# A change to a kernel

A Trainium2 kernel in raw Bass. Each change is traced through the code before it is run; then its result is given, and at the end why.

## The inputs

From the reference program:

~~~python
D_MODEL = 1024
BATCH = 1
SEQ = 512
DEPTH = 2
N_A_LAYERS = DEPTH // 2
N_B_LAYERS = DEPTH - N_A_LAYERS
EPS = 1e-6
A_HEADS = 8
A_DK = 128
A_DV = 256
A_QK_W = A_HEADS * A_DK
A_V_W = A_HEADS * A_DV
A_CONV_CH = 2 * A_QK_W + A_V_W
A_IN_W = A_CONV_CH + A_V_W + 2 * A_HEADS
CONV_W = 4
CHUNK = 64
B_Q_HEADS = 32
B_KV_HEADS = 4
B_GROUP = B_Q_HEADS // B_KV_HEADS
B_HD = 64
B_W = B_Q_HEADS * B_HD
B_KV_W = B_KV_HEADS * B_HD
WINDOW = 128
BLOCK = 128
N_BUCKETS = 32
MAX_DIST = 128
N_MIXERS = 2
POOL_WINDOWS = (2, 4, 8, 16)
N_POOL_GROUPS = len(POOL_WINDOWS)
POOL_GROUP_DIM = D_MODEL // N_POOL_GROUPS
CONV_KERNEL = 31
D_FF = ((8 * D_MODEL // 3 + 255) // 256) * 256
RMS_EPS = 1e-6
LN_EPS = 1e-5
FFN_RESIDUAL_WEIGHT = 0.5
N_POOL_LAYERS = len(range(0, DEPTH, N_MIXERS))
N_CONV_LAYERS = len(range(1, DEPTH, N_MIXERS))
_drawn_inputs = setup_inputs
def setup_inputs(seed=0):
    out = dict(first_inputs(seed))
    for name, value in second_inputs(seed + 1).items():
        if name != "x":
            out[name + "_2"] = value
    return out
def setup_inputs(seed=0):
    import zlib
    import numpy as np
    out = dict(_drawn_inputs(seed))
    spreads = {}
    factors = {'a_norm': 2.756,
     'a_o_gain': 4.891,
     'kv_norm': 8.0,
     'k_gain': 8.0,
     'b_norm': 8.0,
     'b_q_gain': 8.0,
     'b_sinks': 64.0,
     'pool_b_2': 200.0,
     'conv_b_pw1_2': 200.0,
     'conv_b_dw_2': 200.0,
     'conv_ln_b_2': 200.0,
     'conv_b_pw2_2': 200.0,
     'norm_g_2': 8.0,
     'ffn_w_in_2': 4.272,
     'ffn_w_out_2': 4.262,
     'pool_w_2': 2.956,
     'pool_scale_2': 32.184,
     'conv_w_pw1_2': 35.339,
     'conv_w_dw_2': 35.662,
     'conv_ln_g_2': 64.0,
     'conv_w_pw2_2': 26.998}
    for name, (base, spread) in spreads.items():
        noise = np.random.default_rng([zlib.crc32(name.encode()), seed]).standard_normal(out[name].shape)
        drawn = base * np.exp(spread * noise) if base else spread * noise
        out[name] = __import__('jax').numpy.asarray(drawn.astype(out[name].dtype))
    for name, factor in factors.items():
        out[name] = (out[name] * factor).astype(out[name].dtype)
    return out
~~~

## The kernel

This version passes the check below. Parts that the changes do not touch are left out, as marked.

~~~python
import math
from contextlib import ExitStack
import numpy as np
import concourse.bass as bass
from concourse import mybir
F32 = mybir.dt.float32
F32R = mybir.dt.float32r
ACT = mybir.ActivationFunctionType
ALU = mybir.AluOpType
P = 128
D = 1024
T = 512
KC = D // P
# ... lines 14 to 40 left out
T_B = T_KV + 2
# ... lines 42 to 69 left out
        self.sem, self.names = sem, names
# ... lines 71 to 82 left out
    def before(self, eng, name, i=0):
# ... lines 84 to 107 left out
def build(nc, x, a_norm, a_w_in, a_conv, a_A_log, a_dt_bias, a_o_gain, a_w_out, kv_norm, w_kv,
# ... lines 109 to 112 left out
    with ctx:
        def sb(name, shape, dt=F32, into=ctx):
            return into.enter_context(nc.sbuf_tensor(name, shape, dt))
        def sem(name):
            return ctx.enter_context(nc.semaphore(name))
# ... lines 118 to 127 left out
        ones = sb("ones", [P, P])
# ... lines 129 to 144 left out
        with ExitStack() as s:
            n_sq = sb("n_sq", [P, 2, T], into=s)
            n_sum = sb("n_sum", [P, T], into=s)
# ... lines 148 to 216 left out
            sb("below_out", [P, NORM_COLS], into=s)
            y_tok = sb("y_tok", [P, TC, D], into=s)
        rel_scratch = nc.dram_tensor("rel_scratch", [B_HEADS, 3 * P], F32, kind="Internal").ap()
        rel_band = bass.AP(tensor=rel_scratch.tensor, offset=0, ap=[[3 * P, B_HEADS], [1, P], [1, 2 * P]])
        ps = ctx.enter_context(nc.psum_tensor("ps", [P, 8, T], F32))
        raw_loaded = [sem("raw_loaded0"), sem("raw_loaded1")]
        hi_done = sem("hi_done")
        lo_done = sem("lo_done")
        chunk_done = sem("chunk_done")
        in_free = sem("in_free")
        out_free = sem("out_free")
        pair_ready = sem("pair_ready")
        a_hi_ready = sem("a_hi_ready")
        conv_pad = sem("conv_pad")
        norm_out = sem("norm_out")
        sq_ready, sum_ready, stat_ready = sem("sq_ready"), sem("sum_ready"), sem("stat_ready")
        root_ready, inv_ready, wide_ready, bcast_ready, rstd_ready = (
            sem("root_ready"), sem("inv_ready"), sem("wide_ready"), sem("bcast_ready"), sem("rstd_ready"))
        hf_ready, h_hi_ready, h_ready = sem("hf_ready"), sem("h_hi_ready"), sem("h_ready")
        x_loaded, rows_clear, rows_loaded, small_loaded = (
            sem("x_loaded"), sem("rows_clear"), sem("rows_loaded"), sem("small_loaded"))
        consts, cols_ready, x_ready = sem("consts"), sem("cols_ready"), sem("x_ready")
        setup_pe, rel_ready, rel_stored = sem("setup_pe"), sem("rel_ready"), sem("rel_stored")
        rel_chain = sem("rel_chain")
# ... lines 241 to 246 stand in the diff
            c = PARAMS[name] + k
            return cols[:, c:c + 1]
        def cols256(w, c):
            return w[:, c].rearrange("(k p) n -> p k n", p=P)
        def rows256(w, r):
            return w[r, :].rearrange("(k p) n -> p k n", p=P)
        def load(sp, t, src, i=None, period=0):
            sp.wait_ge(lo_done, at(lambda u: u - 2 + SPLIT_CREDIT + 1, t, i, period))
            n = 1024 if len(src.shape) == 3 and src.shape[1] == 2 else 256
            dst = w_raw[:, t % 2].rearrange("p (k n) -> p k n", n=n)
            sp.dma_start(dst, src).then_inc(raw_loaded[t % 2], 16)
        def round_tile(act, t, i=None, period=0):
            act.wait_ge(raw_loaded[t % 2], at(lambda u: 16 * (u // 2 + 1), t, i, period))
            if t >= 2 or i is not None:
                act.wait_ge(chunk_done, at(lambda u: chunks_before(u - 1) + CHUNK_CREDIT, t, i, period))
            nc.scalar.activation(w_hi[:, t % 2], w_raw[:, t % 2], ACT.Copy).then_inc(hi_done, 1)
        def split_tile(dve, t, i=None, period=0):
            dve.wait_ge(hi_done, at(lambda u: u + 1, t, i, period))
            nc.vector.tensor_tensor(w_lo[:, t % 2], w_raw[:, t % 2], w_hi[:, t % 2].bitcast(F32),
                                    ALU.subtract).then_inc(lo_done, 1)
        def arriving(pe, h_from, wh, wl, banks):
            for k in range(KC):
                pe.wait_ge(h_ready, h_from + k + 1)
                for c in range(2):
                    w, dst = slice(k * 256 + c * P, k * 256 + c * P + P), ps[:, banks[c]]
# ... lines 272 to 283 left out
        def pe_tile(pe, t, i=None, period=0, h_from=None, all_free=False):
# ... lines 285 to 287 left out
            if kind == "I":
# ... lines 289 to 293 left out
                for c in range(2):
                    terms = []
                    for k in range(KC):
                        w = slice(k * 256 + c * P, k * 256 + c * P + P)
                        terms.append((wh[:, w], wl[:, w], h_hi[:, k], h_lo[:, k]))
                    products(ps[:, bank + c], terms).then_inc(chunk_done, 1)
            else:
# ... lines 301 to 305 left out
                for n in range(8):
                    pe.wait_ge(out_free, at(out_before, t, i, period) + (n - 4 + OUT_CREDIT + 1))
                    terms = []
                    for k in range(2):
                        if kind == "O":
                            w = slice(k * D + n * P, k * D + n * P + P)
                            terms.append((wh[:, w], wl[:, w], a_hi[:, buf, k], a_lo[:, buf, k]))
                        else:
                            g = n // 2
                            w = slice((2 * g + k) * 256 + (n % 2) * P, (2 * g + k) * 256 + (n % 2) * P + P)
                            terms.append((wh[:, w], wl[:, w], h_hi[:, 2 * g + k], h_lo[:, 2 * g + k]))
                    products(ps[:, 4 + n % 4], terms).then_inc(chunk_done, 1)
        def add_chunks(dve, t, ns, i=None, period=0, scale=1.0, bias=None):
            for n in ns:
                dve.wait_ge(chunk_done, at(chunks_before, t, i, period) + (n + 1 + CHUNK_CREDIT))
                src = ps[:, 4 + n % 4]
                if bias is not None:
                    ins = nc.vector.scalar_tensor_tensor(xT[:, n], src, col(bias, n), xT[:, n], ALU.add, ALU.add)
                else:
                    ins = nc.vector.scalar_tensor_tensor(xT[:, n], src, scale, xT[:, n], ALU.mult, ALU.add)
# ... lines 326 to 330 left out
        def in_all_free(eng, t, i=None, period=0):
            eng.wait_ge(in_free, at(in_before, t, i, period) + IN_CREDIT)
        def out_all_free(eng, t, i=None, period=0):
            eng.wait_ge(out_free, at(out_before, t, i, period) + OUT_CREDIT)
        def act_squares(act, m, ready, src=None):
            for n in range(KC):
                ready(act, n)
                if n >= 2:
                    act.wait_ge(sum_ready, 7 * m + n - 1)
                elif m and n == 1:
                    act.wait_ge(stat_ready, m)
                elif m:
                    act.wait_ge(sum_ready, 7 * m)
                nc.scalar.activation(n_sq[:, n % 2], (xT if src is None else src)[:, n], ACT.Square).then_inc(sq_ready, 1)
        def pool_sums(pool, m):
            for n in range(KC - 1):
                pool.wait_ge(sq_ready, 8 * m + n + 1)
                if n:
                    pool.wait_ge(sum_ready, 7 * m + n)
                elif m:
                    pool.wait_ge(stat_ready, m)
                if n == 0:
                    ins = nc.gpsimd.tensor_copy(n_sum[:], n_sq[:, 0])
                else:
                    ins = nc.gpsimd.tensor_tensor(n_sum[:], n_sum[:], n_sq[:, n % 2], ALU.add)
# ... lines 356 to 367 stand in the diff
                ins = nc.tensor.matmul(ps[:, 7, c * P:c * P + P], n_rb[:, c * P:c * P + P], ident[:],
                                       start=True, stop=True)
            ins.then_inc(bcast_ready, 1)
        def act_root(act, m, e=0):
            nc.scalar.activation(table_junk[:], eps[:, 0:1], ACT.Sqrt).then_inc(junk_ready, 1)
            act.wait_ge(stat_ready, m + 1)
            if m:
# ... lines 375 to 381 stand in the diff
            nc.vector.reciprocal(tok[:, 4:8], tok[:, 0:4]).then_inc(inv_ready, 1)
            dve.wait_ge(inv_ready, m + 1)
            nc.vector.tensor_copy(n_rb[:].rearrange("p (c q) -> p c q", q=P),
                                  tok[:, 4:8].rearrange("p (c o) -> p c o", o=1).to_broadcast([P, TC, P])
                                  ).then_inc(wide_ready, 1)
            dve.wait_ge(bcast_ready, m + 1)
            if copied:
                nc.vector.tensor_copy(n_rstd[:], ps[:, 7]).then_inc(rstd_ready, 1)
                dve.wait_ge(rstd_ready, COPIED.index(m) + 1)
        def dve_h(dve, m, q, gain, prev_tile=None):
            rstd = n_rstd[:] if m in COPIED else ps[:, 7]
            if prev_tile is not None:
                wait_chunk(dve, prev_tile, 1)
            for n in range(KC + 1):
                if n < KC:
                    if n >= 2:
                        dve.wait_ge(h_ready, 8 * q + n - 1)
                    nc.vector.scalar_tensor_tensor(n_h[:, n % 2], xT[:, n], col(*gain(n)), rstd,
                                                   ALU.mult, ALU.mult).then_inc(hf_ready, 1)
                if n >= 1:
                    dve.wait_ge(h_hi_ready, 8 * q + n)
                    nc.vector.tensor_tensor(h_lo[:, n - 1], n_h[:, (n - 1) % 2],
                                            h_hi[:, n - 1].bitcast(F32), ALU.subtract).then_inc(h_ready, 1)
        def act_h(act, q):
# ... lines 406 to 427 left out
                     + [f"os{a}" for a in heads] + [f"or{a}" for a in heads])
        a_act = Marks(sem("a_act"), [f"sq{c}" for c in range(4)] + ["rq", "rk"]
                      + [f"eg{a}" for a in heads] + [f"d{a}" for a in heads]
                      + [f"Tc{l}{a}" for l in range(LEVELS - 1) for a in heads]
                      + [f"nw{a}" for a in heads] + [f"vn{c}{a}" for c in range(TC) for a in heads]
                      + [f"os{a}{d}" for a in heads for d in range(2)] + [f"or{a}" for a in heads]
                      + [f"z{c}" for c in range(4)])
        a_dve = Marks(sem("a_dve"), [f"gw{a}" for a in heads] + [f"bw{a}" for a in heads]
                      + ["rinv"] + [f"rw{c}" for c in range(4)]
                      + [f"msk{a}" for a in heads] + [f"nrm{c}" for c in range(4)]
                      + [f"{x}{a}" for a in heads for x in ("db", "lt", "qk", "qd", "u0", "u1")]
                      + [f"{x}{a}" for a in heads for x in ("kb", "kd")]
                      + [x for l in lv for x in ([f"P{l}{a}" for a in heads]
                         + ([f"vb{l - 1}{a}" for a in heads] if l < 3 else []) + [f"U{l}{a}" for a in heads])]
                      + [f"S{c}{a}" for c in range(TC - 1) for a in heads]
                      + ["orinv0", "orw0", "orinv1", "orw1"]
                      + [x for a in heads for x in (f"oc{a}", f"og{a}0", f"og{a}1")]
                      + [f"gt{a}{d}" for a in heads for d in range(2)])
        QKV = range(8)
        n_act = Marks(sem("n_act"), [f"silu{c}" for c in QKV])
        n_dve = Marks(sem("n_dve"), [f"cv{c + u}{j}" for c in QKV[::2] for j in range(TAPS) for u in range(2)])
        def a_tile_at(k, i):
            if isinstance(i, int) and i == A_PAIRS - 1 and k >= 6:
                return T_KV - 8 + k, None, 0
# ... lines 452 to 462 stand in the diff
                                          ident[0:16, 0:16])
            gates_pe.done("ab", ins)
        def pe_cumulate(pe):
            gates_dve.wait(pe, "g")
            g = gate["g"][:].rearrange("p c h -> p (c h)")
            gates_pe.done("cum", nc.tensor.matmul(ps[:, 6, 0:32], tri[:], g, start=True, stop=True))
            gates_pe.done("total", nc.tensor.matmul(ps[:, 6, 32:64], ones[:], g, start=True, stop=True))
        def act_gates(act):
            g = gate
            gates_pe.wait(act, "abT")
            gates_act.done("abc", nc.scalar.activation(masked[0:16, 0], ps[0:16, 6], ACT.Copy))
            gates_pe.wait(act, "ab")
            abp = ps[:, 7, 0:64].rearrange("p (c j) -> p c j", j=16)
            gates_act.done("beta", nc.scalar.activation(g["beta"][:], abp[:, :, 0:8], ACT.Sigmoid))
            gates_dve.wait(act, "z")
            gates_act.done("abs", nc.scalar.activation(g["t1"][:], g["t0"][:], ACT.Abs))
            gates_act.wait(act, "abs")
            gates_act.done("exp", nc.scalar.activation(g["t1"][:], g["t1"][:], ACT.Exp, scale=-1.0))
            gates_dve.wait(act, "u")
            gates_act.done("ln", nc.scalar.activation(g["t2"][:], g["u"][:], ACT.Ln))
            act.wait_ge(small_loaded, SMALL)
            gates_act.done("alog", nc.scalar.activation(a_neg[:], a_log[:], ACT.Exp))
        def act_decays(act):
            g = gate
# ... lines 487 to 492 left out
        def dve_gates(dve):
# ... lines 494 to 499 left out
            gates_dve.done("z", v.tensor_tensor(g["t0"][:], abp[:, :, 8:16], wide(a_dt), ALU.add))
# ... lines 501 to 503 left out
            gates_dve.done("u", v.tensor_scalar(g["u"][:], g["t1"][:], 1.0, None, ALU.add))
            gates_dve.wait(dve, "u")
            gates_dve.done("um1", v.tensor_scalar(g["t0"][:], g["u"][:], -1.0, None, ALU.add))
# ... lines 507 to 513 left out
            gates_dve.done("l2", v.tensor_tensor(g["t1"][:], g["t1"][:], g["t2"][:], ALU.add))
            gates_dve.wait(dve, "l2")
            gates_dve.done("sp", v.tensor_tensor(g["t1"][:], g["t1"][:], g["t3"][:], ALU.add))
# ... lines 517 to 519 left out
        def dve_decays(dve):
# ... lines 521 to 526 left out
            gates_dve.done("neg", v.tensor_tensor(g["t3"][:], tot, g["neg_cum"][:], ALU.add))
# ... lines 528 to 533 left out
        def pe_filler(pe, tiles, i=None, period=0, h_from=None):
            def parts():
                for u in tiles:
                    pe.wait_ge(lo_done, at(lambda w: w + 1 + SPLIT_CREDIT, u, i, period))
                    wh, wl = w_hi[:, u % 2], w_lo[:, u % 2]
                    if h_from is not None and u == tiles[0]:
                        pe.wait_ge(in_free, in_before(u) + IN_CREDIT)
                        arriving(pe, h_from, wh, wl, (0, 1))
                        for _ in range(2 * KC):
                            yield
                        continue
                    for c in range(2):
                        pe.wait_ge(in_free, at(in_before, u, i, period) + (c - 1 + IN_CREDIT))
                        for k in range(KC):
                            w, dst = slice(k * 256 + c * P, k * 256 + c * P + P), ps[:, c]
                            nc.tensor.matmul(dst, wh[:, w], h_hi[:, k], start=k == 0, stop=False)
                            nc.tensor.matmul(dst, wh[:, w], h_lo[:, k], start=False, stop=False)
                            ins = nc.tensor.matmul(dst, wl[:, w], h_hi[:, k], start=False, stop=k == KC - 1)
                            if k == KC - 1:
                                ins.then_inc(chunk_done, 1)
                            yield
            left = parts()
            def emit(n=None):
                while n is None or n > 0:
                    if next(left, left) is left:
                        break
                    n = None if n is None else n - 1
            return emit
        def halves(ap, l, u):
            return ap.rearrange("p (n u h) -> p n u h", u=2, h=1 << l)[:, :, u]
# ... lines 564 to 571 stand in the diff
            mm, tr = nc.tensor.matmul, nc.tensor.transpose
            v = lambda t, a, c: t[:, a, c * P:c * P + P]
            pb = lambda b, c: ps[:, b, c * P:c * P + P]
            k0, r, period = a_tile_at(0, i)
            fill = pe_filler(pe, range(k0, k0 + (2 if last_pair(i) else 6)), r, period)
            fill(4)
            out_all_free(pe, *a_tile_at(0, i))
            for c in range(4):
                a_act.wait(pe, f"sq{c}", i)
                for q in range(TC):
                    ins = mm(ps[:, 6, 4 * c + q:4 * c + q + 1], square[:, c, q * P:q * P + P], ones[:, 0:1],
                             start=True, stop=True)
                a_pe.done(f"ss{c}", ins)
            for a in heads:
                a_dve.wait(pe, f"gw{a}", i)
                for c in range(TC):
                    ins = mm(pb(4 + a, c), v(g_wide, a, c), tri[:], start=True, stop=True)
                a_pe.done(f"gb{a}", ins)
            for a in heads:
                a_dve.wait(pe, f"bw{a}", i)
                for c in range(TC):
                    ins = mm(pb(2 + a, c), v(b_wide, a, c), ident[:], start=True, stop=True)
                a_pe.done(f"bb{a}", ins)
            fill(2)
            for c in range(4):
# ... lines 597 to 605 left out
            fill(2)
# ... lines 607 to 616 left out
            fill(2)
# ... lines 618 to 622 left out
            fill(2)
            for l in range(LEVELS):
                if l:
# ... lines 626 to 641 left out
                    fill(3)
# ... lines 643 to 648 left out
                    fill(2)
                if l < LEVELS - 1:
# ... lines 651 to 655 left out
                    fill(2)
# ... lines 657 to 661 left out
            for c in range(TC):
# ... lines 663 to 671 left out
                fill(2)
# ... lines 673 to 686 left out
                fill(2)
            fill(4)
            for a in heads:
                for q in range(TC):
                    for d in range(2):
                        a_act.wait(pe, f"os{a}{d}", i)
                        ins = mm(ps[:, 4, 4 * a + q:4 * a + q + 1], square[:, 2 * a + d, q * P:q * P + P],
                                 ones[:, 0:1], start=d == 0, stop=d == 1)
                a_pe.done(f"os{a}", ins)
            fill(8)
            for a in heads:
                a_dve.wait(pe, f"orw{a}", i)
                a_act.wait(pe, "or1", i)
                for q in range(TC):
                    ins = mm(pb(4 + a, q), square[:, 2 * a, q * P:q * P + P], ident[:], start=True, stop=True)
                a_pe.done(f"or{a}", ins)
            fill()
            for k in (6, 7):
                pe_tile(pe, *a_tile_at(k, i))
        def act_take_q(act, c, i):
            if isinstance(i, int) and i < 0:
                wait_chunk(act, c // 2, c % 2)
            else:
                t, r, period = a_tile_at(2 + c // 2, i)
                wait_chunk(act, t, c % 2, r, period)
            if c >= 2:
                n_dve.wait(act, f"cv{c - 2}{TAPS - 1}", i)
            elif not isinstance(i, int):
                n_dve.before(act, f"cv{c + 6}{TAPS - 1}", i)
            nc.scalar.activation(conv_in[:, c % 2, TAPS - 1:], ps[:, c % 2], ACT.Copy).then_inc(in_free, 1)
        def act_silu(act, c, i):
            n_dve.wait(act, f"cv{c}{TAPS - 1}", i)
            n_act.done(f"silu{c}", nc.scalar.activation(qkv[:, c], qkv[:, c], ACT.Silu))
# ... lines 720 to 728 stand in the diff
            act_take_q(act, 3, -1)
            round_tile(act, 3)
            act_silu(act, 0, -1)
            act_silu(act, 1, -1)
            act_take_q(act, 4, -1)
            act_take_q(act, 5, -1)
            round_tile(act, 4)
            act_silu(act, 2, -1)
            act_silu(act, 3, -1)
            act_take_q(act, 6, -1)
            act_take_q(act, 7, -1)
            for c in range(4, 8):
                act_silu(act, c, -1)
        def act_a(act, i):
            fn = nc.scalar.activation
            last = last_pair(i)
            def take_z(c):
                t, r, period = a_tile_at(c // 2, i)
                wait_chunk(act, t, c % 2, r, period)
                fn(z_gate[:, c], ps[:, c % 2], ACT.Copy).then_inc(in_free, 1)
            def take(c):
                if not last:
                    act_take_q(act, c, i)
            def rounded(k):
# ... lines 753 to 837 left out
            buf = pairs_before(t) % 2
            for d in range(2):
                dve.wait_ge(a_hi_ready, at(lambda u: 2 * pairs_before(u), t, i, period) + (d + 1))
                ins = nc.vector.tensor_tensor(a_lo[:, buf, d], src[:, d], a_hi[:, buf, d].bitcast(F32), ALU.subtract)
            ins.then_inc(pair_ready, 1)
        def dve_tap(dve, c, j, i, n=None):
            v = nc.vector
            if j == 0:
                if n is None:
                    t, r, period = a_tile_at(2 + c // 2, i)
                else:
                    t, r, period = c // 2, None, 0
                dve.wait_ge(in_free, at(in_before, t, r, period) + (2 + IN_CREDIT))
            w = (0, 8)[c == 2] if c < 4 else 16 + c - 4
            step = 2 if c < 4 else 4
            for u in range(2):
                src = conv_in[:, u, j:j + T]
                row = PARAMS["a_conv"] + j * 32 + w + u
                tap = cols[:, row:row + 1] if n is not None else cols[:, bass.ds(i * step + (row + step), 1)]
                dst = qkv[:, c + u]
                if j == 0:
                    ins = v.tensor_scalar(dst, src, tap, None, ALU.mult)
                else:
                    n_dve.wait(dve, f"cv{c + u}{j - 1}", i)
                    ins = v.scalar_tensor_tensor(dst, src, tap, dst, ALU.mult, ALU.add)
# ... lines 863 to 872 stand in the diff
                if c < 4:
                    split_tile(dve, 3 + c // 2)
        def dve_a(dve, i):
            v = nc.vector
            last = last_pair(i)
            def convolved(c):
                if not last:
                    for j in range(TAPS):
                        dve_tap(dve, c, j, i)
            def split(k):
                if not last or k <= 1:
                    split_tile(dve, *a_tile_at(k, i))
                elif k in (2, 3):
                    split_tile(dve, T_KV - 4 + k)
            a_pe.before(dve, "o31", i)
            for name, wide in (("g", g_wide), ("beta", b_wide)):
                for a in heads:
                    a_dve.done(f"{name[0]}w{a}", v.tensor_copy(
                        by_chunk(wide[:, a]), gate_col(name, i, a).to_broadcast([P, TC, P])))
            split(1)
            a_act.wait(dve, "rk", i)
            a_act.wait(dve, "rq", i)
            a_dve.done("rinv", v.reciprocal(tok[:, 0:16], tok[:, 0:16]))
            a_dve.wait(dve, "rinv", i)
# ... lines 897 to 902 left out
            for a in heads:
                a_act.wait(dve, f"eg{a}", i)
                a_dve.done(f"msk{a}", v.tensor_tensor(by_chunk(masked[:, a]), by_chunk(ps[:, 4 + a]), mask4, ALU.add))
# ... lines 906 to 949 left out
            for c in range(TC - 1):
                for a in heads:
# ... lines 952 to 954 left out
                    else:
                        decayed = gate["last"][:, c, bass.ds(i * 2 + a, 1)]
                        ins = v.scalar_tensor_tensor(state[:, a], state[:, a], decayed, ps[:, 4 + a, A_DV:], ALU.mult, ALU.add)
# ... lines 958 to 960 left out
            for a in heads:
                a_act.wait(dve, f"or{a}", i)
                s = slice(4 * a, 4 * a + 4)
# ... lines 964 to 992 left out
            if last:
                split_tile(dve, T_KV)
            else:
                split_tile(dve, 4 + NA, i, NA)
            add_chunks(dve, t + 1, range(0, 8), r, period)
        NB = 2 * len("IIO")
# ... lines 999 to 1007 left out
        b_dve = Marks(sem("b_dve"), [f"{x}{pp}" for pp in range(2) for x in
                      [y for step in ("T0", "T1", "N0", "T2", "N1", "D1", "T3", "N2", "D2", "N3", "D3")
                         for y in {"T": [f"sk{step[1]}", f"add{step[1]}", f"top{step[1]}", f"neg{step[1]}", f"sd{step[1]}"],
# ... lines 1011 to 1070 left out
        def dve_kv(dve):
# ... lines 1072 to 1074 left out
            split_tile(dve, T_KV + 1)
# ... lines 1076 to 1094 left out
            split_tile(dve, T_B)
# ... lines 1096 to 1116 left out
        def pe_b(pe, j, pp):
# ... lines 1118 to 1120 left out
            fill = (lambda n: None) if last else pe_filler(pe, (T_B + 2 + 3 * pp, T_B + 3 + 3 * pp), j, NB)
            def scores(b):
# ... lines 1123 to 1128 left out
                else:
                    b_dve.wait(pe, f"add{b - 1}{pp}", j)
# ... lines 1131 to 1165 left out
            fill(4)
            scores(1)
            fill(4)
            turn(0)
            scores(2)
            fill(4)
# ... lines 1172 to 1174 left out
            fill(4)
# ... lines 1176 to 1179 left out
            fill(3)
# ... lines 1181 to 1183 left out
            fill(2)
            turn(3)
            fill(3)
            values(3)
            fill(8)
            fill(0)
# ... lines 1190 to 1259 left out
        def dve_b(dve, j, pp):
# ... lines 1261 to 1266 left out
            def tops(b):
# ... lines 1268 to 1272 left out
                for hh in range(4):
                    o = (hh // 2) * 256
                    ins = v.tensor_tensor_reduce(
                        out=probs[:, b % 2, hh, 0:w], in0=ps[:, 2 + hh % 2, o:o + w],
                        in1=bias_cur[:, pp, hh, 0:w], scale=1.0, scalar=-3.0e38, op0=ALU.add, op1=ALU.max,
                        accum_out=r["max"][:, hh:hh + 1])
                m(f"add{b}", ins)
                own(f"add{b}")
# ... lines 1281 to 1284 left out
            def norms(b):
                w, r = width(b), {k: x[:, b % 2] for k, x in small.items()}
                b_act.wait(dve, f"se{b}{pp}", j)
                m(f"dn{b}", v.tensor_tensor(r["den"], r["sum"], r["sinke"], ALU.add))
# ... lines 1289 to 1298 left out
            split_tile(dve, t + 1, j, NB)
# ... lines 1300 to 1313 left out
            if not last:
                split_tile(dve, t + 2, j, NB)
# ... lines 1316 to 1323 left out
            if not last:
                split_tile(dve, t + 3, j, NB)
            add_chunks(dve, t_out, range(2, 8), i, NB)
        def pe_b_first(pe):
# ... lines 1328 to 1330 left out
            fill = pe_filler(pe, (T_B, T_B + 1))
            fill(16)
            pe_q_squares(pe, -1, 1)
            fill(16)
# ... lines 1335 to 1345 left out
        def dve_b_first(dve):
            q_dve.begin(dve, 5)
            b_dve.begin(dve)
            split_tile(dve, T_B + 1)
            dve_q_inverse(dve, -1, 1)
            dve_q_scale(dve, -1, 1)
            split_tile(dve, T_B + 2)
# ... lines 1353 to 1412 left out
        def dve_ff(dve, f):
            t = T_FF[f]
            split_tile(dve, t + 1)
            split_tile(dve, t + 2)
            ff_product(dve, f, t, 0)
            ff_pair(dve, f, t)
            with dve.Fori(0, FF_STEPS // 2) as i:
                for r in range(2):
                    u = t + 2 + 3 * r
                    split_tile(dve, u + 1, i, 6)
                    split_tile(dve, u + 2, i, 6)
                    ff_product(dve, f, u, 1 + r, i)
                    add_chunks(dve, u + 2, range(0, 2), i, 6, scale=0.5)
                    split_tile(dve, u + 3, i, 6)
# ... lines 1427 to 1431 left out
            if end + 1 < len(TILES):
                split_tile(dve, end + 1)
# ... lines 1434 to 1455 left out
        def dve_pool(dve, m, q, gain):
# ... lines 1457 to 1464 left out
            for n in range(KC + 1):
                if n < KC:
# ... lines 1467 to 1470 left out
                    for lvl in range(g + 1):
# ... lines 1472 to 1476 left out
                        step(v.tensor_tensor(dst[:, a:b], src[:, a - back:b - back], src[:, a + ahead:b + ahead], ALU.add))
# ... lines 1478 to 1487 left out
            for n in range(8):
                wait_chunk(dve, T_POOL, n)
                step(v.tensor_scalar(pool_y[:, n % 2], ps[:, 4 + n % 4], col("pool_b", n), col("pool_scale", n),
                                     ALU.add, ALU.mult))
                v.tensor_tensor(xT[:, n], xT[:, n], pool_y[:, n % 2], ALU.add).then_inc(out_free, 1)
                if n == 1:
                    split_tile(dve, T_POOL + 1)
# ... lines 1495 to 1513 left out
        def pe_conv(pe, m, q):
# ... lines 1515 to 1523 left out
            for c in range(TC):
                for n in range(KC):
                    ins = nc.tensor.matmul(ps[:, 0, c:c + 1], dw_y[:, n, c * P:c * P + P], ones[:, 0:1],
# ... lines 1527 to 1582 left out
        def dve_glu(dve, base, i=None):
            v, t = nc.vector, T_PW1 + base
            for c in range(2):
# ... lines 1586 to 1591 left out
                v.scalar_tensor_tensor(g[:, :, DW_PAD:DW_PAD + T], src, bias, glu_s[:, c:c + 1], ALU.add,
                                       ALU.mult).then_inc(in_free, 2)
        def dve_taps(dve, i=None, t=None):
# ... lines 1595 to 1598 left out
            if t is not None:
                split_tile(dve, t, i, NC)
# ... lines 1601 to 1603 left out
            for j in range(PE_TAPS, DW):
                if t is not None and j == (PE_TAPS + DW) // 2:
                    split_tile(dve, t + 1, i, NC)
                for c in range(2):
# ... lines 1608 to 1611 left out
                    if j == PE_TAPS:
                        ins = v.tensor_scalar(y, src, tap, pc(PARAMS["dw_b"] + c), ALU.mult, ALU.add)
                    else:
                        done = 2 * (j - PE_TAPS) + c - 1
                        dve.wait_ge(dw_step, before * DW_STEPS + done if i is None else i * DW_STEPS + done)
                        ins = v.scalar_tensor_tensor(y, src, tap, y, ALU.mult, ALU.add)
                    ins.then_inc(dw_step, 1)
        def dve_taps_add(dve, i=None):
            for c in range(2):
# ... lines 1621 to 1625 left out
                nc.vector.tensor_tensor(y, y, ps[:, 4 + c:5 + c, :], ALU.add).then_inc(taps_added, 1)
        def dve_conv(dve, m):
# ... lines 1628 to 1635 left out
            split_tile(dve, T_PW1 + 1)
            split_tile(dve, T_PW1 + 2)
# ... lines 1638 to 1660 left out
            split_tile(dve, T_PW2 + 1)
# ... lines 1662 to 1666 left out
            for s in range(4):
                add_chunks(dve, T_PW2 + s, range(8), bias="pw2_b" if s == 3 else None)
                if s < 3:
                    split_tile(dve, T_PW2 + s + 2)
# ... lines 1671 to 1705 left out
            act.dma_start(param_rows[:, 1], dw[0:P]).then_inc(rows_loaded, 16)
            act.dma_start(param_rows[0:DW_ROWS - P, 2], dw[P:DW_ROWS]).then_inc(rows_loaded, 16)
            for name, v in (("k_gain", k_gain.rearrange("(o d) -> o d", o=1)), ("q_gain", b_q_gain)):
                r = PARAMS[name] % P
                for u in range(2):
                    act.dma_start(param_rows[r:r + 1, 4, u * B_HD:(u + 1) * B_HD], v).then_inc(rows_loaded, 16)
            return n + 6
        ROW_LOADS = 20
        setup_const = sem("setup_const")
        def gp_setup(pool):
            n = 0
            def step(ins):
                nonlocal n
                n += 1
                ins.then_inc(setup_const, 1)
                pool.wait_ge(setup_const, n)
            pool.memset(param_rows[:], 0.0).then_inc(rows_clear, 1)
            step(pool.memset(ident[:], 0.0))
            step(pool.affine_select(out=ident[:], in_=ident[:], compare_op=ALU.not_equal, fill=1.0, base=0,
                                    pattern=[[-1, P]], channel_multiplier=1))
            step(pool.memset(ones[:], 1.0))
            step(pool.memset(half_ones[:], 0.0))
            step(pool.memset(half_ones[0:B_HD, 0:1], 1.0))
            step(pool.memset(half_ones[B_HD:P, 1:2], 1.0))
# ... lines 1730 to 1736 stand in the diff
            step(pool.affine_select(out=flip[:], in_=flip[:], compare_op=ALU.not_equal, fill=1.0, base=-(P - 1),
                                    pattern=[[1, P]], channel_multiplier=1))
            step(pool.memset(causal[:], 0.0))
            step(pool.affine_select(out=causal[:], in_=causal[:], compare_op=ALU.is_ge, fill=MASKED, base=0,
                                    pattern=[[1, P]], channel_multiplier=-1))
            step(pool.memset(level_mask[:], 0.0))
            m = level_mask[:, 0].rearrange("p (n u) -> p n u", u=2)[:, :, 1:2]
            step(pool.affine_select(out=m, in_=m, compare_op=ALU.not_equal, fill=1.0, base=0,
                                    pattern=[[-2, P // 2], [0, 1]], channel_multiplier=1))
            for l in range(1, LEVELS):
                b = 1 << l
                m = level_mask[:, l].rearrange("p (n r) -> p n r", r=2 * b)[:, :, 0:b]
                step(pool.memset(m, 1.0))
                step(pool.affine_select(out=m, in_=m, compare_op=ALU.is_ge, fill=0.0, base=-b,
                                        pattern=[[-2 * b, P // (2 * b)], [0, b]], channel_multiplier=1))
                step(pool.affine_select(out=m, in_=m, compare_op=ALU.is_ge, fill=0.0, base=2 * b - 1,
                                        pattern=[[2 * b, P // (2 * b)], [0, b]], channel_multiplier=-1))
            return n
        FIRST_CONSTS = 3 + 3 + 4
        SETUP_CONSTS = 11 + 4 + 2 + 3 * (LEVELS - 1)
        def gp_relative(pool):
            pool.wait_ge(rel_ready, 1)
            pool.dma_start(rel_scratch, rel_line).then_inc(rel_stored, 16)
            pool.wait_ge(rel_stored, 16)
        def pe_setup(pe):
            pe.sem_inc(chunk_done, CHUNK_CREDIT)
            pe.wait_ge(setup_const, FIRST_CONSTS)
            pe.wait_ge(x_loaded, 16 * TC)
            for k in range(KC):
                if k >= 6:
                    pe.wait_ge(x_ready, k - 5)
                for q in range(TC):
                    ins = nc.tensor.transpose(ps[:, 2 + k % 6, q * P:q * P + P], x_tok[:, q, k * P:k * P + P], ident[:])
                ins.then_inc(setup_pe, 1)
            pe.wait_ge(rows_loaded, 16 * ROW_LOADS)
            for r in range(5):
                ins = nc.tensor.transpose(ps[:, r // 4, (r % 4) * P:(r % 4) * P + P], param_rows[:, r], ident[:])
            ins.then_inc(setup_pe, 1)
        def act_setup(act):
            act.sem_inc(in_free, IN_CREDIT)
            act.wait_ge(small_loaded, SMALL)
            nc.scalar.activation(wab_hi[:], wab_raw[:], ACT.Copy).then_inc(wab_round, 1)
            round_tile(act, 0)
        wab_round, wab_ready = sem("wab_round"), sem("wab_ready")
        def dve_setup(dve):
            v = nc.vector
            dve.sem_inc(lo_done, SPLIT_CREDIT)
            dve.sem_inc(out_free, OUT_CREDIT)
# ... lines 1785 to 1790 stand in the diff
            v.tensor_tensor(wab_lo[:], wab_raw[:], wab_hi[:].bitcast(F32), ALU.subtract).then_inc(wab_ready, 1)
            split_tile(dve, 0)
        def dve_relative(dve):
            v = nc.vector
            dve.wait_ge(small_loaded, SMALL)
            v.transpose(rel_T, rel_in).then_inc(rel_chain, 1)
            v.memset(rel_line, MASKED).then_inc(rel_chain, 1)
            dve.wait_ge(rel_chain, 2)
            for bucket, first, n in bucket_runs():
                o = P - 1 + first
                ins = v.tensor_copy(rel_line[:, o:o + n], rel_T[:, bucket:bucket + 1].to_broadcast([B_HEADS, n]))
                ins.then_inc(rel_chain, 1)
            dve.wait_ge(rel_chain, 2 + len(bucket_runs()))
            dve.sem_inc(rel_ready, 1)
        out_dve = sem("out_dve")
        def dve_output(dve, m):
            v = nc.vector
            for n in range(KC):
                v.scalar_tensor_tensor(dw_y[:, n], xT[:, n], col("final_g", n), n_rstd[:], ALU.mult,
                                       ALU.mult).then_inc(out_dve, 1)
            for q in range(1, TC, 2):
                dve.wait_ge(y_pe, q + 1)
                v.tensor_copy(y_tok[:, q], ps[:, 2 * q:2 * q + 2].rearrange("p k t -> p (k t)")).then_inc(y_ready, 1)
        y_act = sem("y_act")
# ... lines 1815 to 1841 left out
        def _(sp):
            sp_setup(sp)
            wi = a_w_in[0]
            for k, c in enumerate((0, A_QK_W, 2 * A_QK_W, 2 * A_QK_W + 256)):
                load(sp, k, cols256(wi, slice(c, c + 256)))
# ... lines 1847 to 1860 left out
            for k in range(2):
                load(sp, T_KV + k, cols256(w_kv, slice(256 * k, 256 * k + 256)))
            for k, c in enumerate((0, B_W)):
                load(sp, T_B + k, cols256(b_w_in[0], slice(c, c + 256)))
# ... lines 1865 to 1873 left out
            load(sp, T_FF[0] - 1, rows256(b_w_out[0], slice(B_W - 256, B_W)))
            def ff(f):
                t, (l, k) = T_FF[f], FF_W[f]
                w_in, w_out = ffn_w_in[l, k], ffn_w_out[l, k]
                load(sp, t, cols256(w_in, slice(0, 256)))
                load(sp, t + 1, cols256(w_in, slice(FF, FF + 256)))
# ... lines 1880 to 1885 left out
                load(sp, end_of(f), rows256(w_out, slice(FF - 256, FF)))
# ... lines 1887 to 1890 left out
            for c in range(2):
                load(sp, T_PW1 + c, cols256(pw1_w[0], slice(D * c, D * c + 256)))
# ... lines 1893 to 1895 left out
            for s in range(4):
                load(sp, T_PW2 + s, rows256(pw2_w[0], slice(256 * s, 256 * s + 256)))
# ... lines 1898 to 1900 left out
        def _(pool):
            assert gp_setup(pool) == SETUP_CONSTS
            gp_relative(pool)
            pool_sums(pool, 1)
# ... lines 1905 to 1909 left out
            pool_sums(pool, 2)
            assert gp_pool_consts(pool) == POOL_CONSTS
            for m in range(3, 7):
                pool_sums(pool, m)
            gp_taps(pool)
            for m in range(7, 10):
                pool_sums(pool, m)
# ... lines 1917 to 1946 left out
                    act_h(act, q)
            norm(2, 3, T_B_END - 1)
            act_ff(act, 0)
            norm(3, 4, end_of(0))
            round_tile(act, T_POOL + 1)
            norm(4, 5, T_POOL)
            act_ff(act, 1)
            norm(5, 6, end_of(1))
            act_ff(act, 2)
            norm(6, 7, end_of(2))
            ln_act.begin(act)
            act_conv(act, 7)
            norm(8, 8, T_PW2 + 3)
            act_ff(act, 3)
            norm(9, None, end_of(3))
            act_output(act)
        @block.vector
        def _(dve):
            dve_setup(dve)
            dve.wait_ge(cols_ready, 1)
            dve_rstd(dve, 0)
            dve_h(dve, 0, 0, gain_of("a_norm"))
            dve.wait_ge(setup_const, SETUP_CONSTS)
            gates_dve.begin(dve)
# ... lines 1971 to 1977 stand in the diff
            gates_act.wait(dve, "last")
            with dve.Fori(0, A_PAIRS - 1) as i:
                dve_a(dve, i)
            dve_a(dve, A_PAIRS - 1)
            dve_rstd(dve, 1, copied=True)
            dve_h(dve, 1, 1, gain_of("kv_norm"))
            kv_dve.begin(dve)
            dve_kv(dve)
            dve_h(dve, 1, 2, gain_of("b_norm"), prev_tile=T_KV + 1)
            dve_b_first(dve)
            with dve.Fori(0, B_KV - 1) as j:
                for pp in range(2):
                    dve_b(dve, j, pp)
            for pp in range(2):
                dve_b(dve, B_KV - 1, pp)
            dve_rstd(dve, 2)
            dve_h(dve, 2, 3, gain_of("norm_g", 0))
            dve_ff(dve, 0)
            dve_rstd(dve, 3, copied=True)
            dve_pool(dve, 3, 4, gain_of("norm_g", KC))
            dve_rstd(dve, 4)
            dve_h(dve, 4, 5, gain_of("norm_g", 2 * KC))
            dve_ff(dve, 1)
            dve_rstd(dve, 5)
# ... lines 2002 to 2073 left out
~~~

## The check

Each version is built for the chip and then run in the instruction-level simulator with its race detector on. The run must end, and the outputs must be finite and agree with the reference within bounds. A version can fail by a data race, a semaphore race, a deadlock, NaN or inf, wrong values, a read of memory that it has not written, or a refusal by the build. The simulator fills memory that was never written with NaN and refuses most reads of bytes that still belong to an earlier tile. The race detector takes semaphore waits and drains, with what follows from them, as order. Queue order serves between TensorE's matmuls and transposes, except in the row-tile case below; on another engine it does not order a compute instruction's write after an earlier compute instruction's read, whatever the distance. It also counts as data races, when nothing orders them, two engines on one PSUM bank and 32-partition quadrant, reads included; two matmuls from different row tiles of one tiling mode into one bank and quadrant; and two Pool instructions in which different Q7 cores both read or both write the same 16 partitions, the cores being counted from each operand's start partition. A wait on an engine's compute instruction covers its earlier compute instructions. Most reads of SBUF or PSUM bytes last written under another tensor's name are refused, padding included.

## Change 1, to the kernel above

~~~diff
--- before.py
+++ after.py
@@ -241,6 +241,7 @@
         SMALL = 16 * 5
         COPIED = (1, 3, 7, 9)
         junk_ready = sem("junk_ready")
+        total_ready = sem("total_ready")
         bias_loaded = [sem("bias_loaded0"), sem("bias_loaded1")]
         out_stored, y_ready, y_pe = sem("out_stored"), sem("y_ready"), sem("y_pe")
         def col(name, k):
@@ -356,12 +357,9 @@
                 ins.then_inc(sum_ready, 1)
         def pe_stat(pe, m, t):
             out_all_free(pe, t)
-            pe.wait_ge(sq_ready, 8 * m + 8)
-            pe.wait_ge(sum_ready, 7 * m + 7)
+            pe.wait_ge(total_ready, m + 1)
             for c in range(TC):
-                q = slice(c * P, c * P + P)
-                nc.tensor.matmul(ps[:, 6, c:c + 1], n_sum[:, q], ones[:, 0:1], start=True, stop=False)
-                ins = nc.tensor.matmul(ps[:, 6, c:c + 1], n_sq[:, (KC - 1) % 2, q], ones[:, 0:1], start=False, stop=True)
+                ins = nc.tensor.matmul(ps[:, 6, c:c + 1], n_sum[:, c * P:c * P + P], ones[:, 0:1], start=True, stop=True)
             ins.then_inc(stat_ready, 1)
             pe.wait_ge(wide_ready, m + 1)
             for c in range(TC):
@@ -375,7 +373,19 @@
                 act.wait_ge(inv_ready, m)
             nc.scalar.activation(tok[:, 0:4], ps[:, 6, 0:4], ACT.Sqrt, bias=eps[:, e:e + 1],
                                  scale=1.0 / D).then_inc(root_ready, 1)
+        def dve_sum(dve, n):
+            dve.wait_ge(sq_ready, n + 1)
+            if n:
+                dve.wait_ge(sum_ready, n)
+            if n == 0:
+                ins = nc.vector.tensor_copy(n_sum[:], n_sq[:, 0])
+            else:
+                ins = nc.vector.tensor_tensor(n_sum[:], n_sum[:], n_sq[:, n % 2], ALU.add)
+            ins.then_inc(sum_ready, 1)
         def dve_rstd(dve, m, copied=False):
+            dve.wait_ge(sq_ready, 8 * m + 8)
+            dve.wait_ge(sum_ready, 7 * m + 7)
+            nc.vector.tensor_tensor(n_sum[:], n_sum[:], n_sq[:, (KC - 1) % 2], ALU.add).then_inc(total_ready, 1)
             dve.wait_ge(root_ready, m + 1)
             if m:
                 dve.wait_ge(wide_ready, m)
@@ -452,11 +462,12 @@
             return 4 + k, i, NA
         def last_pair(i):
             return isinstance(i, int) and i == A_PAIRS - 1
-        def pe_gates(pe):
+        def pe_gates(pe, fill):
             pe.wait_ge(h_ready, 8)
             pe.wait_ge(small_loaded, SMALL)
             gates_pe.done("abT", products(ps[0:16, 6], [(wab_hi[:, k], wab_lo[:, k], h_hi[:, k], h_lo[:, k])
                                                         for k in range(KC)]))
+            fill(4)
             gates_act.wait(pe, "abc")
             for c in range(TC):
                 ins = nc.tensor.transpose(ps[:, 7, 16 * c:16 * c + 16], masked[0:16, 0, c * P:c * P + P],
@@ -564,8 +575,8 @@
         def pe_a_first(pe):
             n = pe_filler(pe, range(4), h_from=0)
             n(16)
-            pe_gates(pe)
-            n(16)
+            pe_gates(pe, n)
+            n(12)
             pe_cumulate(pe)
             n()
         def pe_a(pe, i):
@@ -720,9 +731,9 @@
         def act_a_first(act):
             n_act.begin(act, n_act.n)
             round_tile(act, 1)
-            act_gates(act)
             act_take_q(act, 0, -1)
             act_take_q(act, 1, -1)
+            act_gates(act)
             act_decays(act)
             round_tile(act, 2)
             act_take_q(act, 2, -1)
@@ -863,10 +874,11 @@
                 n_dve.done(f"cv{c + u}{j}", ins)
         def dve_a_first(dve):
             n_dve.begin(dve, n_dve.n)
+            split_tile(dve, 1)
             dve_gates(dve)
-            split_tile(dve, 1)
             dve_decays(dve)
             split_tile(dve, 2)
+            dve.wait_ge(conv_pad, 1)
             for c in QKV[::2]:
                 for j in range(TAPS):
                     dve_tap(dve, c, j, -1, 0)
@@ -1730,7 +1742,6 @@
             for k, e in enumerate((EPS, A_DK * EPS, B_HD * EPS, LN_EPS)):
                 step(pool.memset(eps[:, k:k + 1], e))
             assert n == FIRST_CONSTS
-            pool_sums(pool, 0)
             step(pool.affine_select(out=tri[:], in_=ones[:], compare_op=ALU.is_ge, fill=0.0, base=0,
                                     pattern=[[1, P]], channel_multiplier=-1))
             step(pool.memset(flip[:], 0.0))
@@ -1785,6 +1796,9 @@
             for k in range(KC):
                 dve.wait_ge(setup_pe, k + 1)
                 v.tensor_copy(xT[:, k], ps[:, 2 + k % 6]).then_inc(x_ready, 1)
+                if k >= 2:
+                    dve_sum(dve, k - 2)
+            dve_sum(dve, KC - 2)
             dve.wait_ge(setup_pe, KC + 1)
             v.tensor_copy(cols[:], ps[:, 0:2].rearrange("p k t -> p (k t)")[:, 0:5 * P]).then_inc(cols_ready, 1)
             dve.wait_ge(wab_round, 1)
@@ -1971,7 +1985,6 @@
             a_dve.begin(dve)
             dve.wait_ge(h_ready, KC)
             nc.vector.memset(conv_in[:, :, 0:TAPS - 1], 0.0).then_inc(conv_pad, 1)
-            dve.wait_ge(conv_pad, 1)
             dve_a_first(dve)
             dve_relative(dve)
             gates_dve.wait(dve, "be")
~~~

### Trace

1. Hunks, in order.
- New semaphore `total_ready`.
- `pe_stat`: waits `total_ready` m+1 instead of `sq_ready`/`sum_ready`. One matmul per `c` into bank 6 column `c`, no longer reading `n_sq`.
- `dve_sum(n)`: DVE form of the running sum (`n_sq`, `n_sum`, `sum_ready`).
- `dve_rstd`: adds `n_sq[:, 1]` into `n_sum` and increments `total_ready`.
- `pe_gates(pe, fill)`: `fill(4)` between `abT` and the wait on `abc`; `pe_a_first` then fills 12.
- `act_a_first`: takes 0 and 1 before `act_gates`.
- `dve_a_first`: `split_tile(dve, 1)` before `dve_gates`; the `conv_pad` wait moves in front of the taps.
- `gp_setup`: `pool_sums(pool, 0)` removed.
- `dve_setup`: `dve_sum(k-2)` for k=2..7, then `dve_sum(6)`.
- Vector block: the old `conv_pad` wait removed.

2. Counts for m=0. k=2..7 gives sums 0..5, and the last call gives sum 6: seven increments, so `sum_ready` is 7 as with the Pool version. `dve_rstd(0)` waits `sq_ready` 8 and `sum_ready` 7, then raises `total_ready` to 1. `pe_stat(0)` waits 1.

3. Can the setup loop lock? At k=2 DVE has issued copies 0..2, then waits `sq_ready` 1. Square 0 for m=0 has no sum wait. At k=5, sum 3 needs square 3, which waits `sum_ready` 2, already given by sum 1. At k=7, sum 5 needs square 5, which waits 4. Sum 6 needs square 6, which waits 5; square 7 waits 6. PE waits `x_ready` k-5 for k=6,7, raised by the early copies. No cycle on these lines. The `ready` function of norm 0 and the place of `act_setup` in the ACT block are left out. `act_setup` itself needs no late DVE step: tile 0's load waits only `SPLIT_CREDIT - 1`, which DVE posts first.

4. Does the later place of the total lock anything? `dve_rstd(0)` comes after `wab_round` and `split_tile(dve, 0)`, which need `act_setup`. ACT's root now depends on that through `stat_ready`. With `act_setup` before the root this is acyclic; the printed lines do not show another order.

5. Hazards on `n_sq` and `n_sum`, m=0. `dve_sum(n)` reads slot n%2 after `sq_ready` n+1. ACT rewrites that slot at n+2 after `sum_ready` n+1. The in-place add waits `sum_ready` n, which closes DVE's own read-after-write and write-after-read. The total reads slot 1 after square 7 and `n_sum` after sum 6.

6. Hazards for m=1 and onward. Square n=0 writes slot 0, last read by sum 6, covered by `sum_ready` 7m. Square n=1 writes slot 1, last read by DVE's total; it waits `stat_ready` m, which PE raises after waiting `total_ready` m. Square n=2 waits 7m+1. Pool's first copy into `n_sum` waits `stat_ready` m, after PE's reads and DVE's write. DVE's total waits 7m+7, all of Pool's sums. For m=9: squares to 80, sums to 70, total 10.

7. Semaphore race, since DVE and Pool both increment `sum_ready`? Pool's first increment (to 8) follows `stat_ready` 1, which follows the total, which follows DVE's seventh. It also follows `sq_ready` 9, which ACT reaches only after its wait for 7. No earlier wait can be met by Pool's increments.

8. Does each `pe_stat` have a `dve_rstd`? `pe_stat` already waits `wide_ready` m+1, which only `dve_rstd` is seen to raise. The calls for the conv part are left out, but the pairing was needed before too.

9. What went with the Pool sums? ACT's `act_root` reads `eps`, formerly ordered through Pool's `sum_ready`. Now: `eps` steps, then PE's wait on `FIRST_CONSTS` (10 = 2+1+3+4), `setup_pe`, DVE copy, `x_ready` or `sum_ready`, then ACT. Still ordered. `ones` is covered by the same wait. `tri` is read after DVE waited `SETUP_CONSTS`, then `gates_dve` "g". Pool may now write `tri`, `flip`, `causal` and `level_mask` before PE has read `x_tok`; whether any of these shares bytes with `x_tok` is in omitted lines, so nothing is concluded from it.

10. PSUM in norm 0. Bank 6 held transpose k=4, whose DVE copy precedes the total. Bank 7 held k=5; PE writes it after `wide_ready`. The `stop=True` single matmuls write four separate columns, each with its own start, and nothing accumulates across them, so clearing the bank's bits harms no sum.

11. PE fill counts. The first `n(16)` emits tile 0 through `arriving` and uses 16 yields. `fill(4)` enters tile 1: `lo_done` 2+credit, then `in_free` 2+(0-1) = 1+credit, then k=0..3 of bank 0. The split of tile 1 is now ahead of `dve_gates`, and needs only `round_tile(act, 1)`, ACT's first work here. `act_take_q(act, 0, -1)` is now ahead of `act_gates`. So neither side waits for `abc`.

12. `n(12)` emits k=4..7 of chunk 0 and k=0..7 of chunk 1, whose wait is 2+credit, met by take 1. It ends exactly at tile 1's end, never asking for tile 2, whose split comes after `dve_decays` and so after `pe_cumulate`. Had it run one step further, it would have locked; 4+12 = 16 prevents that. `round_tile(act, 2)` wants tile 0's chunks, finished.

13. Open group in bank 0 while the transposes go to bank 7: different banks, and the Trainium skill's PSUM page says `first_mm` clears only its own bank's bits. ACT reads bank 6 (`abc`) or bank 1 while PE writes bank 0; the reuse of bank 0 waits take 0. Bank 7 is rewritten after `h_ready` 8, past DVE's rstd reads.

14. Early takes write `conv_in[:, 0..1, 3:]`. They wait for tile 0's chunks, which follow `h_ready` 8, so all norm and setup reads by PE and DVE are past. The pad memset touches columns 0..2, other bytes. Its wait, `dve.wait_ge(conv_pad, 1)`, stands directly before the first tap; `dve_gates`, the splits and `dve_decays` show no read of `conv_in`.

15. Operands: DVE adds are fp32 SBUF, 128 partitions, both inputs starting at partition 0. Values differ only in the rounding of one add.

16. Weighing. No fault found on printed lines. The riskiest access is DVE's total reading `n_sq` slot 1 and rewriting `n_sum`, closed by PE's `total_ready` wait feeding `stat_ready` m, on which ACT and Pool wait. Remaining doubt lies in the hidden ACT order and in the byte sharing of Pool's constants. The forecast is a pass.

Verdict before the run: it passes the check (chance of passing: 80 in 100).

### Result

The version passed the check.

## Why change 1 passed

A near version deadlocked:

~~~text
DeadlockException: Deadlock detected!
simulate(): machine quiescent with 52 timeline(s) still parked — deadlock:
  core 0 I-1001: parked on SemWait { wait: SyncWait { sync_type: semaphore, id: 142, ant_name: Some("gates_pe"), wait_mode: sem_ge_imm, wait_value: Some(6), wait_reg: None }, receive_overhead_ns: 8 }
  core 0 I-13442: parked on SemWait { wait: SyncWait { sync_type: semaphore, id: 103, ant_name: Some("lo_done"), wait_mode: sem_ge_reg, wait_value: None, wait_reg: Some("SP_tmp_71") }, receive_overhead_ns: 0 }
[cut]
~~~

From that version to this one:

~~~diff
--- before.py
+++ after.py
@@ -732,7 +732,7 @@
             n_act.begin(act, n_act.n)
             round_tile(act, 1)
-            act_gates(act)
             act_take_q(act, 0, -1)
             act_take_q(act, 1, -1)
+            act_gates(act)
             act_decays(act)
             round_tile(act, 2)
~~~

The easiest place to break is the new `fill(4)` between `abT` and `gates_act.wait(pe, "abc")`. The first `n(16)` uses up tile 0, so this fill opens tile 1. For `c = 0` the filler waits on `in_free` at `in_before(u) + (0 - 1 + IN_CREDIT)`; with two chunks before tile 1 that is `IN_CREDIT + 1`, one take. PE must get past it before it emits the transposes that raise `ab`.

In this version `act_take_q(act, 0, -1)` and `act_take_q(act, 1, -1)` stand before `act_gates(act)`. They need only tile 0's chunks, already issued, so `in_free` gains its two. The moved `split_tile(dve, 1)` supplies `lo_done` ahead of `dve_gates`.

The near version ran `act_gates(act)` first. ACT then waits there on `gates_pe` for `ab`, while PE waits in `fill(4)` for a take that ACT issues only afterwards: a cycle. The message shows a wait parked on `gates_pe`, likely ACT's wait for `ab`; it names no engine for that wait, and the mark numbering is not printed. The parked `lo_done` wait uses the register `SP_tmp_71`, so it is likely a downstream load on the SP queue. PE's `in_free` wait would be in the cut part.

The rule comes from the code: each queue runs in order, so a wait inside a filler delays every mark behind it.

On a chip. No chip run of this version is shown, and a pass in the simulator leaves that open.

The trace in hindsight. The forecast was right. Step 11 decided it: it computed the `in_free` wait of `fill(4)` as 1+credit and saw that the takes now precede `act_gates`; the near run confirms that this order matters. Step 12 completes it: 4 + 12 = 16 yields end exactly at tile 1. Step 12's remark that one further step "would have locked" leans on the partly left-out `dve_decays` and `act_decays` and is not run. Steps 3, 4, 8 and 9 also leaned on left-out lines; the pass settles their doubts about ACT order and shared bytes for the simulator only.

When filler matmuls are put in front of a PE step that another engine awaits, compute each wait inside the filler and check that the engine which meets it does so before any wait of its own that depends on that PE step, directly or through another engine.
